# A change to a kernel

A Trainium2 kernel in Tile. Each change is traced through the code before it is run; then its result is given, and at the end why.

## The reference

~~~python
import jax, jax.numpy as jnp
from jax import lax
import numpy as np
D_MODEL = 2048
BATCH = 1
SEQ = 256
DEPTH = 1
DEC_BATCH = 8
DEC_SEQ = 4
PAST_LEN = 2048
PAGE_SIZE = 128
D_MIX = D_MODEL
D_CONV = D_MIX // 2
N_CONV_HEADS = 4
D_POOL = D_MIX - D_CONV
N_POOL_GROUPS = 4
POOL_GROUP_W = D_POOL // N_POOL_GROUPS
POOL_WINDOWS = (2, 4, 8, 16)
POOL_MAX = 16
CONV_W = 31
D_FF = 4 * D_MODEL
D_IN = 2 * D_CONV + D_POOL
EPS = 1e-6
kernel_name = "hymba_style_conformer_conv_multiscale_pool_decoder_step"
def rmsnorm(x, g):
    xf = x.astype(jnp.float32)
    y = xf * lax.rsqrt(jnp.mean(xf * xf, axis=-1, keepdims=True) + EPS)
    return (y * g.astype(jnp.float32)).astype(x.dtype)
def layernorm(x, g, b):
    xf = x.astype(jnp.float32)
    mu = jnp.mean(xf, axis=-1, keepdims=True)
    var = jnp.mean(jnp.square(xf - mu), axis=-1, keepdims=True)
    y = (xf - mu) * lax.rsqrt(var + EPS)
    return (y * g.astype(jnp.float32) + b.astype(jnp.float32)).astype(x.dtype)
def depthwise_causal_conv(u_ext, w, b):
    c = u_ext.shape[-1]
    y = lax.conv_general_dilated(
        u_ext, w[:, None, :].astype(u_ext.dtype), window_strides=(1,), padding="VALID",
        dimension_numbers=("NWC", "WIO", "NWC"), feature_group_count=c)
    return y + b
def multiscale_pool(z_ext, pos0):
    bsz, L, _ = z_ext.shape
    H = POOL_MAX - 1
    T = L - H
    zf = z_ext.astype(jnp.float32).reshape(bsz, L, N_POOL_GROUPS, POOL_GROUP_W)
    cs = jnp.concatenate([jnp.zeros_like(zf[:, :1]), jnp.cumsum(zf, axis=1)], axis=1)
    win = jnp.array(POOL_WINDOWS, dtype=jnp.int32)
    hi = H + 1 + jnp.arange(T, dtype=jnp.int32)
    lo = hi[:, None] - win[None, :]
    g_idx = jnp.arange(N_POOL_GROUPS)[None, :]
    s = cs[:, hi] - cs[:, lo, g_idx]
    pos = pos0 + jnp.arange(T, dtype=jnp.int32)
    cnt = jnp.minimum(win[None, :], pos[:, None] + 1).astype(jnp.float32)
    d = s / cnt[None, :, :, None] - zf[:, H:]
    return d.astype(z_ext.dtype)
def trunk_layer(x, hist_conv, hist_pool, pos0, norm1_g, w_in, b_in, conv_w, conv_b,
                ln_g, ln_b, pool_w, pool_scale, w_out, norm2_g, w_ff1, w_ff2):
    bsz, T, _ = x.shape
    h = rmsnorm(x, norm1_g)
    proj = jnp.einsum("btd,de->bte", h, w_in) + b_in
    a, gate, z = proj[..., :D_CONV], proj[..., D_CONV:2 * D_CONV], proj[..., 2 * D_CONV:]
    u = a * jax.nn.sigmoid(gate)
    u_ext = jnp.concatenate([hist_conv.astype(u.dtype), u], axis=1)
    c = jax.nn.silu(layernorm(depthwise_causal_conv(u_ext, conv_w, conv_b), ln_g, ln_b))
    z_ext = jnp.concatenate([hist_pool.astype(z.dtype), z], axis=1)
    d = multiscale_pool(z_ext, pos0)
    p = jnp.einsum("btgc,gce->btge", d, pool_w).reshape(bsz, T, D_POOL) * pool_scale
    mix = jnp.concatenate([c, p], axis=-1)
    x = x + jnp.einsum("btm,md->btd", mix, w_out)
    h2 = rmsnorm(x, norm2_g)
    f = jnp.square(jax.nn.relu(jnp.einsum("btd,df->btf", h2, w_ff1)))
    x = x + jnp.einsum("btf,fd->btd", f, w_ff2)
    return x, u_ext[:, -(CONV_W - 1):], z_ext[:, -(POOL_MAX - 1):]
def setup_inputs(seed: int = 0) -> dict:
    key = jax.random.key(seed)
    ks = jax.random.split(key, 20)
    n = jax.random.normal
    f32 = jnp.float32
    return {
        "x_prompt": n(ks[0], (BATCH, SEQ, D_MODEL), f32),
        "x_sample": n(ks[1], (DEC_BATCH, DEC_SEQ, D_MODEL), f32),
        "state_conv": 0.5 * n(ks[2], (DEPTH, DEC_BATCH, CONV_W - 1, D_CONV), f32),
        "state_pool": n(ks[3], (DEPTH, DEC_BATCH, POOL_MAX - 1, D_POOL), f32),
        "norm1_g": 1.0 + 0.02 * n(ks[4], (DEPTH, D_MODEL), f32),
        "w_in": n(ks[5], (DEPTH, D_MODEL, D_IN), f32) * D_MODEL ** -0.5,
        "b_in": 0.02 * n(ks[6], (DEPTH, D_IN), f32),
        "conv_w": n(ks[7], (DEPTH, CONV_W, D_CONV), f32) * CONV_W ** -0.5,
        "conv_b": 0.02 * n(ks[8], (DEPTH, D_CONV), f32),
        "ln_g": 1.0 + 0.02 * n(ks[9], (DEPTH, D_CONV), f32),
        "ln_b": 0.02 * n(ks[10], (DEPTH, D_CONV), f32),
        "pool_w": n(ks[11], (DEPTH, N_POOL_GROUPS, POOL_GROUP_W, POOL_GROUP_W), f32) * POOL_GROUP_W ** -0.5,
        "pool_scale": 1.0 + 0.1 * n(ks[12], (DEPTH, D_POOL), f32),
        "w_out": n(ks[13], (DEPTH, D_MIX, D_MODEL), f32) * D_MIX ** -0.5,
        "norm2_g": 1.0 + 0.02 * n(ks[14], (DEPTH, D_MODEL), f32),
        "w_ff1": n(ks[15], (DEPTH, D_MODEL, D_FF), f32) * D_MODEL ** -0.5,
        "w_ff2": n(ks[16], (DEPTH, D_FF, D_MODEL), f32) * D_FF ** -0.5,
        "norm_f": 1.0 + 0.02 * n(ks[17], (D_MODEL,), f32),
    }
def reference(x_prompt, x_sample, state_conv, state_pool, norm1_g, w_in, b_in, conv_w, conv_b,
              ln_g, ln_b, pool_w, pool_scale, w_out, norm2_g, w_ff1, w_ff2, norm_f):
    xp, xs = x_prompt, x_sample
    conv_p, pool_p, conv_s, pool_s = [], [], [], []
    zc = jnp.zeros((BATCH, CONV_W - 1, D_CONV), x_prompt.dtype)
    zp = jnp.zeros((BATCH, POOL_MAX - 1, D_POOL), x_prompt.dtype)
    for l in range(DEPTH):
        params = (norm1_g[l], w_in[l], b_in[l], conv_w[l], conv_b[l], ln_g[l], ln_b[l],
                  pool_w[l], pool_scale[l], w_out[l], norm2_g[l], w_ff1[l], w_ff2[l])
        xp, cp, pp = trunk_layer(xp, zc, zp, 0, *params)
        xs, cs_, ps_ = trunk_layer(xs, state_conv[l], state_pool[l], PAST_LEN, *params)
        conv_p.append(cp); pool_p.append(pp); conv_s.append(cs_); pool_s.append(ps_)
    y_prompt = rmsnorm(xp, norm_f)
    y_sample = rmsnorm(xs, norm_f)
    new_conv_prompt = jnp.stack(conv_p, axis=0)
    new_pool_prompt = jnp.stack(pool_p, axis=0)
    new_conv_sample = jnp.stack(conv_s, axis=0)
    new_pool_sample = jnp.stack(pool_s, axis=0)
    return (y_prompt, y_sample, new_conv_prompt, new_pool_prompt, new_conv_sample, new_pool_sample)
_drawn_inputs = setup_inputs
def setup_inputs(seed=0):
    import zlib
    import numpy as np
    out = dict(_drawn_inputs(seed))
    spreads = {}
    factors = {'conv_b': 3.792, 'ln_g': 6.448, 'ln_b': 7.948, 'norm2_g': 3.435, 'norm_f': 2.812}
    for name, (base, spread) in spreads.items():
        noise = np.random.default_rng([zlib.crc32(name.encode()), seed]).standard_normal(out[name].shape)
        drawn = base * np.exp(spread * noise) if base else spread * noise
        out[name] = __import__('jax').numpy.asarray(drawn.astype(out[name].dtype))
    for name, factor in factors.items():
        out[name] = (out[name] * factor).astype(out[name].dtype)
    return out
~~~

## The kernel

This version passes the check below.

~~~python
import itertools
from contextlib import ExitStack, contextmanager
import concourse.bass as bass
import concourse.tile as tile
from concourse import mybir
from concourse._compat import with_exitstack
from concourse.masks import make_identity
F32 = mybir.dt.float32
F32R = mybir.dt.float32r
AF = mybir.ActivationFunctionType
ALU = mybir.AluOpType
AX = mybir.AxisListType
PSUM = bass.MemoryType.PSUM
P = 128
D = 2048
SEQ = 256
NB, NS = 8, 4
T = SEQ + NB * NS
TB = T // 3
DC = DP = 1024
DFF = 8192
CW = 31
CH = CW - 1
PH = 15
EPS = 1e-6
KT = D // P
N8 = DC // P
WINDOWS = (2, 4, 8, 16)
FCH = 2048
US = CH + NS
UO = CH + SEQ
UL = UO + NB * US
ZS = PH + NS
ZO = PH + SEQ
ZL = ZO + NB * ZS
LATER = 1000000
SEQUENCE = [("conv", 0), ("conv", 1), ("conv", 2), ("conv", 3)]
for _g in range(4):
    SEQUENCE += [("pool", 3 - _g), ("conv", 4 + _g)]
GROUPS = (3, 2, 1, 0)
def weight_blocks():
    for kind, i in SEQUENCE:
        cols = (i * P, DC + i * P) if kind == "conv" else (2 * DC + 2 * i * P, 2 * DC + (2 * i + 1) * P)
        for r in range(0, D, 1024):
            yield "w_in", r, cols
    yield "pool_w", 0, (0, P)
    for r in (DC, 0):
        for c in range(0, D, 256):
            yield "w_out", r, (c, c + P)
    for ch in range(0, DFF, FCH):
        for c in range(ch, ch + FCH, 256):
            for r in range(0, D, 1024):
                yield "w_ff1", r, (c, c + P)
        for c in range(0, D, 256):
            for r in range(ch, ch + FCH, 1024):
                yield "w_ff2", r, (c, c + P)
SHARE = {"first": 2, "second": 4, "conv": 7, "pool": 5, "pool_w": 3, "w_out": 6}
VEC = (("norm1_g", 16), ("b_in", 24), ("conv_b", 8), ("ln_g", 8), ("ln_b", 8), ("pool_scale", 8), ("norm2_g", 16), ("norm_f", 16))
OFF, NV = {}, 0
for _k, _n in VEC:
    OFF[_k] = NV
    NV += _n
CWO = NV
NV += N8 * CW
@with_exitstack
def trunk_kernel(ctx: ExitStack, tc: tile.TileContext, io):
    nc = tc.nc
    const = ctx.enter_context(tc.tile_pool(name="const", bufs=1))
    rowp = ctx.enter_context(tc.tile_pool(name="rowp", bufs=4))
    wraw = ctx.enter_context(tc.tile_pool(name="wraw", bufs=3))
    wspl = ctx.enter_context(tc.tile_pool(name="wspl", bufs=4))
    actp = ctx.enter_context(tc.tile_pool(name="actp", bufs=40))
    tmpp = ctx.enter_context(tc.tile_pool(name="tmpp", bufs=8))
    prdp = ctx.enter_context(tc.tile_pool(name="prdp", bufs=2))
    acc = ctx.enter_context(tc.tile_pool(name="acc", bufs=4, space=PSUM))
    cvp = ctx.enter_context(tc.tile_pool(name="cvp", bufs=2, space=PSUM))
    msp = ctx.enter_context(tc.tile_pool(name="msp", bufs=2, space=PSUM))
    seen = {}
    def nm(s):
        seen[s] = seen.get(s, 0) + 1
        return f"{s}{seen[s]}"
    @contextmanager
    def later(by=LATER):
        tc.cur_priority += by
        yield
        tc.cur_priority -= by
    def row(name):
        return rowp.tile([P, T], F32, name=nm(name), tag="row")
    def act(name, **kw):
        return actp.tile([P, T], F32R, name=nm(name), **(kw or {"tag": "act"}))
    def tmp(name, n=T, tag="tmp", bufs=6):
        return tmpp.tile([P, n], F32, name=nm(name), tag=tag, bufs=bufs)
    def ms(name, n=512):
        return msp.tile([P, n], F32, name=nm(name), tag="ms", padded_shape=[P, 512])
    def f32(t):
        return t[:].bitcast(F32)
    def samples(ap, n):
        return ap.rearrange("p (b t) -> p b t", t=n)
    vec = const.tile([P, NV], F32, name="vec")
    xT = const.tile([P, KT, T], F32, name="xT")
    u_all = const.tile([P, N8, UL], F32, name="u_all")
    z_all = const.tile([P, N8, ZL], F32, name="z_all")
    def v(key, j):
        return vec[:, OFF[key] + j : OFF[key] + j + 1]
    blocks = iter(range(io["w"].shape[0]))
    def load(cuts=((0, 8),), x_cuts=()):
        raw = wraw.tile([P, 8, 256], F32, name=nm("wr"), tag="wr")
        src = io["w"][next(blocks)]
        for j, (k0, k1) in enumerate(cuts):
            if j < len(x_cuts):
                a, b = x_cuts[j]
                nc.sync.dma_start(xT[:, a:b, :], io["xT"][:, a:b, :])
            nc.sync.dma_start(raw[:, k0:k1, :], src[:, k0:k1, :])
        return raw
    nc.sync.dma_start(vec[:, 0:CWO], io["vec"][:, 0:CWO])
    raw0 = load(((0, 2), (2, 4), (4, 8)), ((0, 2), (2, 4), (4, 8)))
    raw1 = load(((0, 4), (4, 8)), ((8, 12), (12, 16)))
    nc.sync.dma_start(vec[:, CWO:NV], io["vec"][:, CWO:NV])
    ones = const.tile([P, P], F32, name="ones")
    nc.vector.memset(ones, 1.0)
    few = const.tile([P, 1], F32, name="few")
    def load_table(func, src):
        nc.scalar.activation(few[: src.shape[0], :], src, func)
    load_table(AF.Sqrt, ones[:, 0:1])
    warm = ms("warm")
    for j in range(10):
        nc.tensor.matmul(warm[:, 0:P], ones, ones, start=True, stop=True)
    ident = const.tile([TB, TB], F32, name="ident")
    make_identity(nc, ident)
    rcnt = const.tile([P, PH], F32, name="rcnt")
    for t in range(PH):
        nc.gpsimd.memset(rcnt[:, t : t + 1], 1.0 / (t + 1))
    nc.gpsimd.memset(u_all[:, :, 0:CH], 0.0)
    def rsqrt_rows(total, scale, after=None):
        pt = ms("pt", 3)
        for j in range(3):
            nc.tensor.matmul(pt[:TB, j : j + 1], total[:, j * TB : (j + 1) * TB], ones[:, 0:1], start=True, stop=True)
        s = [const.tile([TB, 3], F32, name=nm("st")) for _ in range(4)]
        nc.vector.tensor_scalar(s[0], pt[:TB, 0:3], scale, EPS, op0=ALU.mult, op1=ALU.add)
        nc.scalar.activation(s[1], s[0], AF.Sqrt)
        if after is not None:
            load_table(after, s[1][:, 0:1])
        nc.vector.reciprocal(s[2], s[1])
        nc.vector.tensor_tensor(s[3], s[2], s[2], op=ALU.mult)
        nc.vector.scalar_tensor_tensor(out=s[3], in0=s[3], scalar=-0.5, in1=s[0], op0=ALU.mult, op1=ALU.mult)
        nc.vector.scalar_tensor_tensor(out=s[2], in0=s[3], scalar=1.5, in1=s[2], op0=ALU.add, op1=ALU.mult)
        dg = tmp("dg")
        for j in range(3):
            nc.vector.tensor_scalar(dg[:TB, j * TB : (j + 1) * TB], ident, s[2][:, j : j + 1], None, op0=ALU.mult)
        pr = ms("pr")
        nc.tensor.matmul(pr[:, :T], ones[:TB, :], dg[:TB, :], start=True, stop=True)
        return pr
    turn = {"n": 0}
    def split(raw, share=0, cut=4):
        parts = []
        for h in range(2):
            hi = wspl.tile([P, 4, 256], F32R, name=nm("whi"), tag="whi")
            lo = wspl.tile([P, 4, 256], F32R, name=nm("wlo"), tag="wlo")
            turn["n"] += share
            eng = nc.gpsimd if turn["n"] >= 8 else nc.vector
            turn["n"] %= 8
            for k in range(0, 4, cut):
                src = raw[:, 4 * h + k : 4 * h + k + cut, :]
                nc.scalar.copy(hi[:, k : k + cut, :], src)
                eng.tensor_tensor(lo[:, k : k + cut, :], src, hi[:, k : k + cut, :].bitcast(F32), op=ALU.subtract)
            parts.append((hi, lo))
        def get(k, m):
            hi, lo = parts[k // 4]
            return hi[:, k % 4, m * P : (m + 1) * P], lo[:, k % 4, m * P : (m + 1) * P]
        return get
    def gemm(banks, rhs, m_outer=False):
        n = len(rhs)
        gets = ready.pop()
        order = [(k, m) for k in range(n) for m in range(len(banks))]
        if m_outer:
            order.sort(key=lambda km: km[1])
        for k, m in order:
            (xh, xl), b = rhs[k], banks[m][:, :T]
            wh, wl = gets[k // 8](k % 8, m)
            nc.tensor.matmul(b, wh, xh, start=k == 0, stop=False)
            nc.tensor.matmul(b, wh, xl, start=False, stop=False)
            nc.tensor.matmul(b, wl, xh, start=False, stop=k == n - 1)
        ready.extend(itertools.islice(weights, 1))
    def bank2():
        return [acc.tile([P, 512], F32, name=nm("ac"), tag="ac") for _ in range(2)]
    hx = []
    for k in range(KT):
        hh, hl = act("hh"), act("hl")
        nc.scalar.activation(hh, xT[:, k, :], AF.Copy, scale=v("norm1_g", k))
        nc.vector.scalar_tensor_tensor(out=hl, in0=xT[:, k, :], scalar=v("norm1_g", k), in1=f32(hh), op0=ALU.mult, op1=ALU.subtract)
        hx.append((hh, hl))
    korder = [2 * g + m for g in GROUPS for m in range(2)]
    def weight_groups():
        yield [split(raw0, SHARE["first"], 2), split(raw1, SHARE["first"])]
        for j, (kind, _) in enumerate(SEQUENCE[1:]):
            yield [split(load(), SHARE[kind if j else "second"]) for _ in range(2)]
        getp = split(load(), SHARE["pool_w"])
        for g in GROUPS:
            yield [lambda k, m, g=g: getp(2 * g + k, m)]
        for _ in range(8):
            get = split(load(), SHARE["w_out"])
            yield [lambda k, m, get=get: get(korder[k], m)]
        for _ in range(8):
            yield [split(load())]
        for _ in range(2 * DFF // 256):
            yield [split(load()) for _ in range(2)]
    weights = weight_groups()
    ready = [next(weights)]
    ssx = row("ssx")
    scratch = z_all[:].rearrange("p k t -> p (k t)")[:, 0 : 5 * 2 * T].rearrange("p (n k t) -> p n k t", n=5, t=T)
    tot = [scratch[:, 0], scratch[:, 1]]
    used = [False, False]
    for q in range(8):
        xq = xT[:, 2 * q : 2 * q + 2, :]
        a = 0 if q in (0, 2, 4) else 1
        dst = scratch[:, 2 if a == 0 else 3 + q % 2] if used[a] else tot[a]
        if a == 0:
            nc.gpsimd.tensor_tensor(dst, xq, xq, op=ALU.mult)
        else:
            nc.scalar.activation(dst, xq, AF.Square)
        if used[a]:
            (nc.vector if a else nc.gpsimd).tensor_tensor(tot[a], tot[a], dst, op=ALU.add)
        used[a] = True
    nc.vector.tensor_tensor(tot[1], tot[1], tot[0], op=ALU.add)
    nc.vector.tensor_tensor(ssx, tot[1][:, 0, :], tot[1][:, 1, :], op=ALU.add)
    nc.gpsimd.memset(z_all[:, :, 0:PH], 0.0)
    rb = row("rb")
    cs = []
    sum_c = row("sum_c")
    def conv_pair(i):
        nc.sync.dma_start(u_all[:, i, UO:UL], io["hist_c"][:, i, :])
        bk = bank2()
        gemm(bk, hx)
        if i == 0:
            nc.scalar.copy(rb, rsqrt_rows(ssx, 1.0 / D, AF.Sigmoid)[:, :T])
        up = u_all[:, i, 0:UO]
        us = samples(u_all[:, i, UO:UL], US)
        ta, tg = tmp("ta"), tmp("tg")
        nc.vector.tensor_tensor(tg, bk[1][:, :T], rb, op=ALU.mult)
        nc.vector.tensor_tensor(ta, bk[0][:, :T], rb, op=ALU.mult)
        nc.scalar.activation(tg, tg, AF.Sigmoid, bias=v("b_in", 8 + i))
        if i == N8 - 1:
            load_table(AF.Sqrt, tg[:, 0:1])
        for out, a, b in ((up[:, CH:UO], ta[:, :SEQ], tg[:, :SEQ]), (us[:, :, CH:US], samples(ta[:, SEQ:T], NS), samples(tg[:, SEQ:T], NS))):
            nc.vector.scalar_tensor_tensor(out=out, in0=a, scalar=v("b_in", i), in1=b, op0=ALU.add, op1=ALU.mult)
        c = actp.tile([P, T], F32, name=nm("c"), tag="c", bufs=8)
        with later():
            pc = cvp.tile([P, SEQ], F32, name=nm("pc"), tag="cv", padded_shape=[P, 512])
            cwv = vec[:, CWO + i * CW : CWO + (i + 1) * CW]
            nc.vector.tensor_scalar(pc, up[:, 0:SEQ], cwv[:, 0:1], v("conv_b", i), op0=ALU.mult, op1=ALU.add)
            for w in range(1, CW):
                dst = pc if w < CW - 1 else c[:, 0:SEQ]
                nc.vector.scalar_tensor_tensor(out=dst, in0=up[:, w : w + SEQ], scalar=cwv[:, w : w + 1], in1=pc, op0=ALU.mult, op1=ALU.add)
            prd = prdp.tile([P, NB, NS, CW], F32, name=nm("prd"), tag="prd", padded_shape=[P, NB, NS, CW])
            for t in range(NS):
                nc.gpsimd.tensor_tensor(prd[:, :, t, :], us[:, :, t : t + CW], cwv[:, None, :].to_broadcast([P, NB, CW]), op=ALU.mult)
            cso = c[:, SEQ:T]
            nc.vector.tensor_reduce(samples(cso, NS), prd, axis=AX.X, op=ALU.add)
            nc.scalar.activation(cso, cso, AF.Identity, bias=v("conv_b", i))
            if i == 0:
                nc.gpsimd.tensor_copy(sum_c, c)
            else:
                nc.gpsimd.tensor_tensor(sum_c, sum_c, c, op=ALU.add)
        cs.append(c)
    dd = {}
    def pool_group(g):
        nc.sync.dma_start(z_all[:, 2 * g : 2 * g + 2, ZO:ZL], io["hist_p"][:, 2 * g : 2 * g + 2, :])
        bk = bank2()
        gemm(bk, hx)
        for m in range(2):
            i = 2 * g + m
            z = z_all[:, i, :]
            zs = samples(z[:, ZO:ZL], ZS)
            tz = tmp("tz", T, "tz", 2)
            nc.vector.tensor_tensor(tz, bk[m][:, :T], rb, op=ALU.mult)
            nc.scalar.activation(z[:, PH:ZO], tz[:, 0:SEQ], AF.Identity, bias=v("b_in", 16 + i))
            nc.scalar.activation(zs[:, :, PH:ZS], samples(tz[:, SEQ:T], NS), AF.Identity, bias=v("b_in", 16 + i))
            s, w = z, 1
            while w < WINDOWS[g]:
                s2 = tmp("s", ZL, "s", 4)
                nc.gpsimd.tensor_tensor(s2[:, 2 * w - 1 :], s[:, 2 * w - 1 :], s[:, w - 1 : ZL - w], op=ALU.add)
                s, w = s2, 2 * w
            d = tmp("d")
            ss = samples(s[:, ZO:ZL], ZS)
            nc.vector.scalar_tensor_tensor(
                out=d[:, w - 1 : SEQ], in0=s[:, PH + w - 1 : ZO], scalar=1.0 / w, in1=z[:, PH + w - 1 : ZO], op0=ALU.mult, op1=ALU.subtract
            )
            nc.vector.scalar_tensor_tensor(
                out=samples(d[:, SEQ:T], NS), in0=ss[:, :, PH:], scalar=1.0 / w, in1=zs[:, :, PH:], op0=ALU.mult, op1=ALU.subtract
            )
            e = tmp("e", PH, "e", 2)
            nc.vector.tensor_tensor(e[:, 0 : w - 1], s[:, PH : PH + w - 1], rcnt[:, 0 : w - 1], op=ALU.mult)
            nc.vector.tensor_tensor(d[:, 0 : w - 1], e[:, 0 : w - 1], z[:, PH : PH + w - 1], op=ALU.subtract)
            dh, dl = act("dh", tag="p", bufs=16), act("dl", tag="p", bufs=16)
            nc.scalar.copy(dh, d)
            nc.vector.tensor_tensor(dl, d, f32(dh), op=ALU.subtract)
            dd[i] = (dh, dl)
    for kind, i in SEQUENCE:
        (conv_pair if kind == "conv" else pool_group)(i)
    with later(2 * LATER):
        nc.sync.dma_start(io["u_out"], u_all[:, :, UO - CH : UL])
        nc.sync.dma_start(io["z_out"], z_all[:, :, ZO - PH : ZL])
    mixp = {}
    for g in GROUPS:
        bk = bank2()
        gemm(bk, [dd[2 * g], dd[2 * g + 1]])
        for m in range(2):
            i = 2 * g + m
            mh, ml = act("ph"), act("pl")
            nc.scalar.activation(mh, bk[m][:, :T], AF.Copy, scale=v("pool_scale", i))
            nc.vector.scalar_tensor_tensor(out=ml, in0=bk[m][:, :T], scalar=v("pool_scale", i), in1=f32(mh), op0=ALU.mult, op1=ALU.subtract)
            mixp[i] = (mh, ml)
    pmean = ms("pmean")
    nc.tensor.matmul(pmean[:, :T], ones, sum_c, start=True, stop=True)
    mean = row("mean")
    nc.scalar.mul(mean, pmean[:, :T], 1.0 / DC)
    ssc = row("ssc")
    for i in range(N8):
        nc.vector.tensor_tensor(cs[i], cs[i], mean, op=ALU.subtract)
        if i == 0:
            nc.scalar.activation(ssc, cs[i], AF.Square)
        else:
            q = tmp("q")
            nc.scalar.activation(q, cs[i], AF.Square)
            nc.vector.tensor_tensor(ssc, ssc, q, op=ALU.add)
    rl = rsqrt_rows(ssc, 1.0 / DC, AF.Silu)
    mixc = []
    for i in range(N8):
        n = tmp("n")
        nc.vector.tensor_tensor(n, cs[i], rl[:, :T], op=ALU.mult)
        mh, ml = act("mh"), act("ml")
        cc = tmp("cc")
        nc.scalar.activation(cc, n, AF.Silu, bias=v("ln_b", i), scale=v("ln_g", i))
        nc.scalar.copy(mh, cc)
        nc.vector.tensor_tensor(ml, cc, f32(mh), op=ALU.subtract)
        mixc.append((mh, ml))
    for g in range(8):
        bk = bank2()
        gemm(bk, [mixp[k] for k in korder])
        for m in range(2):
            nc.vector.tensor_tensor(xT[:, 2 * g + m, :], xT[:, 2 * g + m, :], bk[m][:, :T], op=ALU.add)
    x1 = []
    ss2 = row("ss2")
    for g in range(8):
        bk = bank2()
        gemm(bk, mixc)
        for m in range(2):
            k = 2 * g + m
            xk = xT[:, k, :]
            nc.vector.tensor_tensor(xk, xk, bk[m][:, :T], op=ALU.add)
            kw = {"tag": "p", "bufs": 16} if k < 8 else {"tag": "c", "bufs": 8} if k >= 12 else {}
            ah, al = act("ah", **kw), act("al", **kw)
            nc.scalar.activation(ah, xk, AF.Copy, scale=v("norm2_g", k))
            nc.vector.scalar_tensor_tensor(out=al, in0=xk, scalar=v("norm2_g", k), in1=f32(ah), op0=ALU.mult, op1=ALU.subtract)
            x1.append((ah, al))
            if k == 0:
                nc.scalar.activation(ss2, xk, AF.Square)
            else:
                q = tmp("q")
                nc.scalar.activation(q, xk, AF.Square)
                nc.gpsimd.tensor_tensor(ss2, ss2, q, op=ALU.add)
    r2 = row("r2")
    ssf = row("ssf")
    for ch in range(DFF // FCH):
        fx = []
        for g in range(FCH // 256):
            bk = bank2()
            gemm(bk, x1)
            if ch == 0 and g == 0:
                nc.scalar.copy(r2, rsqrt_rows(ss2, 1.0 / D)[:, :T])
            for m in range(2):
                t = tmp("t")
                nc.vector.scalar_tensor_tensor(out=t, in0=bk[m][:, :T], scalar=0.0, in1=r2, op0=ALU.max, op1=ALU.mult)
                f = tmp("f")
                nc.scalar.activation(f, t, AF.Square)
                fh, fl = act("fh"), act("fl")
                nc.scalar.copy(fh, f)
                nc.vector.tensor_tensor(fl, f, f32(fh), op=ALU.subtract)
                fx.append((fh, fl))
        last = ch == DFF // FCH - 1
        for g in range(8):
            bk = bank2()
            gemm(bk, fx, m_outer=last and g == 7)
            for m in range(2):
                k = 2 * g + m
                xk = xT[:, k, :]
                nc.vector.tensor_tensor(xk, xk, bk[m][:, :T], op=ALU.add)
                if last:
                    if k == 0:
                        nc.scalar.activation(ssf, xk, AF.Square)
                    else:
                        q = tmp("q")
                        nc.scalar.activation(q, xk, AF.Square)
                        nc.vector.tensor_tensor(ssf, ssf, q, op=ALU.add)
                    nc.scalar.activation(xk, xk, AF.Copy, scale=v("norm_f", k))
    rf = rsqrt_rows(ssf, 1.0 / D)
    for k0, n in ((0, 2), (2, 4), (6, 4), (10, 4), (14, 2)):
        xk = xT[:, k0 : k0 + n, :]
        nc.vector.tensor_tensor(xk, xk, rf[:, None, :T].to_broadcast([P, n, T]), op=ALU.mult)
        nc.sync.dma_start(io["yT"][:, k0 : k0 + n, :], xk)
def kernel(**inputs):
    import numpy as np
    import concourse.bacc as _bacc
    import concourse.tile as _tile
    from concourse import mybir as _mybir
    from concourse.bass_utils import run_bass_kernel_spmd as _run
    a = {k: np.asarray(x) for k, x in inputs.items()}
    def cols(x):
        return x.reshape(-1, P).T
    def history(x, room):
        h = x.shape[1]
        x = np.pad(x, ((0, 0), (0, NS), (0, 0))).reshape(NB, room, N8, P)
        return x.transpose(3, 2, 0, 1).reshape(P, N8, NB * room)
    def block(name, row, cols):
        w = a[name].reshape(-1, a[name].shape[-1])[row : row + 1024]
        w = np.concatenate([w[:, c : c + P] for c in cols], axis=1)
        return w.reshape(8, P, 256).transpose(1, 0, 2)
    conv_w = a["conv_w"][0].reshape(CW, N8, P).transpose(2, 1, 0).reshape(P, N8 * CW)
    x = np.concatenate([a["x_prompt"].reshape(SEQ, D), a["x_sample"].reshape(NB * NS, D)])
    arrays = {
        "vec": np.concatenate([cols(a[k].reshape(-1)) for k, _ in VEC] + [conv_w], axis=1),
        "xT": x.T.reshape(KT, P, T).transpose(1, 0, 2),
        "hist_c": history(a["state_conv"][0], US),
        "hist_p": history(a["state_pool"][0], ZS),
        "w": np.stack([block(*b) for b in weight_blocks()]),
    }
    arrays = {f"in_{k}": np.ascontiguousarray(x) for k, x in arrays.items()}
    outs = {"yT": (P, KT, T), "u_out": (P, N8, UL - UO + CH), "z_out": (P, N8, ZL - ZO + PH)}
    nc = _bacc.Bacc("TRN2", target_bir_lowering=False, num_devices=1)
    io = {k[3:]: nc.dram_tensor(k, x.shape, _mybir.dt.from_np(x.dtype), kind="ExternalInput").ap() for k, x in arrays.items()}
    for k, shape in outs.items():
        io[k] = nc.dram_tensor(f"out_{k}", shape, F32, kind="ExternalOutput").ap()
    with _tile.TileContext(nc, schedule_with_timeline_sim=True) as tc:
        trunk_kernel(tc, io)
    r = _run(nc, [arrays], core_ids=[0]).results[0]
    y = r["out_yT"].transpose(1, 0, 2).reshape(D, T).T
    def state(x, h):
        x = x.transpose(2, 1, 0).reshape(-1, N8 * P)
        return x[None, None, :h], x[h:].reshape(1, NB, h + NS, N8 * P)[:, :, NS:]
    cp, cs = state(r["out_u_out"], CH)
    pp, ps = state(r["out_z_out"], PH)
    return tuple(np.ascontiguousarray(o) for o in (y[:SEQ].reshape(1, SEQ, D), y[SEQ:].reshape(NB, NS, D), cp, pp, cs, ps))
~~~

## The check

Each version is built for the chip and then run in the instruction-level simulator with its race detector on. The run must end, and the outputs must be finite and agree with the reference within bounds. A version can fail by a data race, a semaphore race, a deadlock, NaN or inf, wrong values, a read of memory that it has not written, or a refusal by the build. The simulator fills memory that was never written with NaN and refuses most reads of bytes that still belong to an earlier tile. Tile gives a tile its slot at its first write; tiles of one tag take their slots in the order in which the code first writes them, while other ready work may be reordered; a deadlock over slots is found when the kernel is built.

## Change 1, to the kernel above

~~~diff
--- before.py
+++ after.py
@@ -131,10 +131,11 @@
     for t in range(PH):
         nc.gpsimd.memset(rcnt[:, t : t + 1], 1.0 / (t + 1))
     nc.gpsimd.memset(u_all[:, :, 0:CH], 0.0)
-    def rsqrt_rows(total, scale, after=None):
+    def rsqrt_rows(parts, scale, after=None):
         pt = ms("pt", 3)
         for j in range(3):
-            nc.tensor.matmul(pt[:TB, j : j + 1], total[:, j * TB : (j + 1) * TB], ones[:, 0:1], start=True, stop=True)
+            for n, t in enumerate(parts):
+                nc.tensor.matmul(pt[:TB, j : j + 1], t[:, j * TB : (j + 1) * TB], ones[:, 0:1], start=n == 0, stop=n == len(parts) - 1)
         s = [const.tile([TB, 3], F32, name=nm("st")) for _ in range(4)]
         nc.vector.tensor_scalar(s[0], pt[:TB, 0:3], scale, EPS, op0=ALU.mult, op1=ALU.add)
         nc.scalar.activation(s[1], s[0], AF.Sqrt)
@@ -206,7 +207,6 @@
             yield [split(load()) for _ in range(2)]
     weights = weight_groups()
     ready = [next(weights)]
-    ssx = row("ssx")
     scratch = z_all[:].rearrange("p k t -> p (k t)")[:, 0 : 5 * 2 * T].rearrange("p (n k t) -> p n k t", n=5, t=T)
     tot = [scratch[:, 0], scratch[:, 1]]
     used = [False, False]
@@ -222,8 +222,6 @@
             (nc.vector if a else nc.gpsimd).tensor_tensor(tot[a], tot[a], dst, op=ALU.add)
         used[a] = True
     nc.vector.tensor_tensor(tot[1], tot[1], tot[0], op=ALU.add)
-    nc.vector.tensor_tensor(ssx, tot[1][:, 0, :], tot[1][:, 1, :], op=ALU.add)
-    nc.gpsimd.memset(z_all[:, :, 0:PH], 0.0)
     rb = row("rb")
     cs = []
     sum_c = row("sum_c")
@@ -232,7 +230,8 @@
         bk = bank2()
         gemm(bk, hx)
         if i == 0:
-            nc.scalar.copy(rb, rsqrt_rows(ssx, 1.0 / D, AF.Sigmoid)[:, :T])
+            nc.scalar.copy(rb, rsqrt_rows([tot[1][:, 0, :], tot[1][:, 1, :]], 1.0 / D, AF.Sigmoid)[:, :T])
+            nc.gpsimd.memset(z_all[:, :, 0:PH], 0.0)
         up = u_all[:, i, 0:UO]
         us = samples(u_all[:, i, UO:UL], US)
         ta, tg = tmp("ta"), tmp("tg")
@@ -322,8 +321,9 @@
         else:
             q = tmp("q")
             nc.scalar.activation(q, cs[i], AF.Square)
-            nc.vector.tensor_tensor(ssc, ssc, q, op=ALU.add)
-    rl = rsqrt_rows(ssc, 1.0 / DC, AF.Silu)
+            if i < N8 - 1:
+                nc.vector.tensor_tensor(ssc, ssc, q, op=ALU.add)
+    rl = rsqrt_rows([ssc, q], 1.0 / DC, AF.Silu)
     mixc = []
     for i in range(N8):
         n = tmp("n")
@@ -356,9 +356,10 @@
             if k == 0:
                 nc.scalar.activation(ss2, xk, AF.Square)
             else:
-                q = tmp("q")
-                nc.scalar.activation(q, xk, AF.Square)
-                nc.gpsimd.tensor_tensor(ss2, ss2, q, op=ALU.add)
+                q2 = tmp("q")
+                nc.scalar.activation(q2, xk, AF.Square)
+                if k < KT - 1:
+                    nc.gpsimd.tensor_tensor(ss2, ss2, q2, op=ALU.add)
     r2 = row("r2")
     ssf = row("ssf")
     for ch in range(DFF // FCH):
@@ -367,7 +368,7 @@
             bk = bank2()
             gemm(bk, x1)
             if ch == 0 and g == 0:
-                nc.scalar.copy(r2, rsqrt_rows(ss2, 1.0 / D)[:, :T])
+                nc.scalar.copy(r2, rsqrt_rows([ss2, q2], 1.0 / D)[:, :T])
             for m in range(2):
                 t = tmp("t")
                 nc.vector.scalar_tensor_tensor(out=t, in0=bk[m][:, :T], scalar=0.0, in1=r2, op0=ALU.max, op1=ALU.mult)
@@ -389,12 +390,13 @@
                     if k == 0:
                         nc.scalar.activation(ssf, xk, AF.Square)
                     else:
-                        q = tmp("q")
-                        nc.scalar.activation(q, xk, AF.Square)
-                        nc.vector.tensor_tensor(ssf, ssf, q, op=ALU.add)
+                        qf = tmp("q")
+                        nc.scalar.activation(qf, xk, AF.Square)
+                        if k < KT - 1:
+                            nc.vector.tensor_tensor(ssf, ssf, qf, op=ALU.add)
                     nc.scalar.activation(xk, xk, AF.Copy, scale=v("norm_f", k))
-    rf = rsqrt_rows(ssf, 1.0 / D)
-    for k0, n in ((0, 2), (2, 4), (6, 4), (10, 4), (14, 2)):
+    rf = rsqrt_rows([ssf, qf], 1.0 / D)
+    for k0, n in ((0, 1), (1, 2), (3, 4), (7, 4), (11, 3), (14, 2)):
         xk = xT[:, k0 : k0 + n, :]
         nc.vector.tensor_tensor(xk, xk, rf[:, None, :T].to_broadcast([P, n, T]), op=ALU.mult)
         nc.sync.dma_start(io["yT"][:, k0 : k0 + n, :], xk)
~~~

### Trace

**Step 1. The diff, hunk by hunk.**
- `rsqrt_rows(parts, ...)`: takes a list. For each of three columns of `pt` (tag `ms`, one bank) there are now `len(parts)` matmuls, with `start=n == 0` and `stop` on the last.
- `ssx = row("ssx")` goes: one `row` tile fewer.
- The vector add of the two halves into `ssx` goes, and the gpsimd memset of `z_all[:, :, 0:PH]` leaves this place.
- `conv_pair(0)`: passes `[tot[1][:, 0, :], tot[1][:, 1, :]]`, views of `z_all`, and issues the memset afterwards.
- Layernorm: the add of `q` into `ssc` is skipped at i = 7, and `[ssc, q]` is passed.
- Second norm: `q` becomes `q2`, the gpsimd add is skipped at k = 15, and `[ss2, q2]` is passed.
- Final norm: `qf`, the add is skipped at k = 15, and `[ssf, qf]` is passed.
- Output chunks change from five to six.

**Step 2. The accumulation inside `pt`.** By hand for two parts:
- j = 0, n = 0: start, column 0 gets part 0's sums for rows 0 to 95.
- j = 0, n = 1: no start, column 0 is added to.
- j = 1, n = 0: start again, in the same bank. Then n = 1 on column 1, and the same on column 2.

Does the start of column 1 spoil column 0? The Trainium skill's PSUM page says that a starting matmul clears the written bits, not the data, over the 2 KiB bank on the quadrants written, and that a later non-start matmul overwrites where the bit is clear. Column 0 is complete before column 1 starts, so its cleared bit is never consulted again. M = 96 covers three whole quadrants, so no partial quadrant is involved. In this order the sums are right.

**Step 3. Could that order be changed?** In `[ssc, q]` the first part is ready after the add at i = 6, the second only after the Square at i = 7. If j = 1, n = 0 were issued before j = 0, n = 1, column 0's bit would be clear and the second part would replace the first. The columns are disjoint, so the question is whether anything orders them. Tile's dependencies on PSUM are kept per bank within a tensor. A pair of TensorE instructions in one bank gets queue order, which means the queue keeps the traced order. All six matmuls write one `pt` tile in one bank, so j = 0, n = 1 stays ahead of j = 1, n = 0. The TensorE page says matmuls start and complete in program order, so queue order is enough. It is the access that carries the most weight here.

**Step 4. Operands of the new matmuls.** `tot[1]` is `scratch[:, 1]`, shape [128, 2, 288]. `[:, 0, :]` is [128, 288], and the slice is [128, 96] in fp32 with unit step in SBUF. `ones[:, 0:1]` is [128, 1] fp32. The output is [96, 1] fp32. Every offset is a multiple of 4 bytes. The pass through `q`, `q2` and `qf` gives [128, 288] fp32 tiles. All are legal for TensorE.

**Step 5. Life of `tot[1]` in `z_all`.** The scratch covers flat elements 0 to 2879 of 8 × 423 = 3384; `tot[1]` is 576 to 1151. Writers by trip:
- q = 1: Square writes `tot[1]` directly.
- q = 3, 5, 6, 7: Square writes scratch 4, 4, 3, 4 and vector adds it.
- Last: `tot[1] += tot[0]`.

Who may overwrite it before the matmuls read it? The memset at columns 0 to 14 reaches flat 846 to 860 for k = 2, inside `tot[1]`. It is now written in the code after the `rsqrt_rows` call, so it follows the read as an ordinary write-after-read on `z_all`. Left in its old place it would have destroyed those sums. The other writers are the `hist_p` DMA and the `z` activations in `pool_group`. The first is `("pool", 3)`, fifth in `SEQUENCE`, hence after `conv_pair(0)`. The tracked accesses on the one tile order all of them.

Is the memset early enough for its own readers? `s[:, w - 1 : ZL - w]` in the first `pool_group` is its first reader and stands later in the code. No unwritten read appears.

**Step 6. A wait cycle through gpsimd?** The memset now waits for the `pt` matmuls. Those wait for the vector add of `tot`, which waits for earlier gpsimd squares and adds. Nothing before the `pt` matmuls in the code depends on the memset. The split for the next group, made at the end of `gemm`, is traced before it. The graph stays acyclic.

**Step 7. Names.** `q` is first an integer in `for q in range(8)`. At i = 1 to 7 of the layernorm loop it is rebound to a tile, so at `rsqrt_rows([ssc, q], ...)` it is the i = 7 tile. `ssc` holds i = 0 to 6. Sum: eight squares, each once. `ss2` holds k = 0 to 14 and `q2` holds k = 15. `ssf` and `qf` match; `qf` is squared before the in-place `norm_f` scaling. Inside `rsqrt_rows`, `n` and `t` are local.

**Step 8. Slots.** Tag `tmp` has 6. The held `q` is followed by `dg`, written after `s[2]`, by which time the earlier squares are released. `q2` lives across one `gemm`, which writes no `tmp`; next comes `dg` again. After `qf`, too, comes `dg`. Tag `row`: rb, sum_c, mean, ssc fill four; ss2 is the fifth and waits for a release. `rb` is last read in the final `SEQUENCE` item and `sum_c` at `pmean`, both before the w_out stage. At the end ss2, r2 and ssf are at most three. Slots suffice.

**Step 9. The last chunks.** (0,1), (1,2), (3,4), (7,4), (11,3), (14,2) cover 0, 1–2, 3–6, 7–10, 11–13, 14–15: sixteen columns, none twice. With n = 1 the broadcast goes from [128, 1, 288] to [128, 1, 288], a repeat count of one, and the shapes agree. Vector has only one PSUM input, `rf`.

**Step 10. Weighing.** No fault was found. The removed vector add is replaced by PSUM accumulation in fp32 with the same total. The riskiest new access is the non-start matmul into `pt` between starts in the same bank, closed by `stop=n == len(parts) - 1` ending each column's group before the next start, in kept queue order. The second is the late read of `tot[1]`, closed by the memset standing after the `rsqrt_rows` call. The expectation is that the run ends with values within bounds.

Verdict before the run: it passes the check (chance of passing: 88 in 100).

### Result

The version passed the check.

## Why change 1 passed

A near version gave wrong values:

~~~text
output 0 (1, 256, 2048): relative error 2.192e-06 (under 2e-2 is asked for); farthest at (0, 248, 696): -2.4908950328826904 for -2.49092435836792
output 1 (8, 4, 2048): relative error 1.117e-01 (under 2e-2 is asked for); farthest at (6, 2, 1002): -0.6213999390602112 for -2.6693053245544434
output 2 (1, 1, 30, 1024): relative error 9.221e-07 (under 2e-2 is asked for); farthest at (0, 0, 4, 426): -2.6963133811950684 for -2.696319341659546
output 3 (1, 1, 15, 1024): relative error 8.336e-07 (under 2e-2 is asked for); farthest at (0, 0, 2, 225): -2.6266510486602783 for -2.626657724380493
[cut]
~~~

From that version to this one:

~~~diff
--- before.py
+++ after.py
@@ -223,5 +223,4 @@
         used[a] = True
     nc.vector.tensor_tensor(tot[1], tot[1], tot[0], op=ALU.add)
-    nc.gpsimd.memset(z_all[:, :, 0:PH], 0.0)
     rb = row("rb")
     cs = []
@@ -233,4 +232,5 @@
         if i == 0:
             nc.scalar.copy(rb, rsqrt_rows([tot[1][:, 0, :], tot[1][:, 1, :]], 1.0 / D, AF.Sigmoid)[:, :T])
+            nc.gpsimd.memset(z_all[:, :, 0:PH], 0.0)
         up = u_all[:, i, 0:UO]
         us = samples(u_all[:, i, UO:UL], US)
~~~

The easiest place to break is `nc.gpsimd.memset(z_all[:, :, 0:PH], 0.0)`, because the sums of squares live in `z_all` through `scratch`. `tot[1]` holds flat elements 576 to 1151 of each partition, and row 2's first 15 columns are 846 to 860. That is columns 270 to 284 of `tot[1][:, 0, :]`, or sample tokens 14 to 28: batch 3, step 2 through batch 7, step 0.

Before the change, `ssx` was taken ahead of the memset, so the zeros fell on dead data. Now the matmuls read `tot[1]` itself. The memset stands after `rsqrt_rows([tot[1][:, 0, :], tot[1][:, 1, :]], ...)`, so Tile orders it after those reads as a write-after-read, and ahead of the first `pool_group`, which needs the zeros.

The near version has the memset right after the last `tot` add. Tile keeps that order too, so half the squares vanish for those 15 tokens and their first norm comes out too large. Its message fits: output 1 is wrong, farthest at (6, 2), which is token 26, while the prompt outputs 0, 2 and 3 agree. Nothing raced; the traced order was itself wrong. The rule comes from the code's overlapping addresses and traced order.

The partial sums in `pt` also hold, since each column's group ends before the next start.

The trace in hindsight. The forecast was right. Step 5 decided it: recounted, flat 846 to 860 does lie inside 576 to 1151, and the near version's run confirms its remark that the old place "would have destroyed those sums". Step 5 stopped short of naming the tokens hit, 14 to 28. Steps 2 and 3, on starts clearing bits in one bank, are borne out in the simulator by the right values; no chip run is shown. The pass also settles the slot doubts of step 8 and the cycle doubt of step 6. No step rested on left-out lines.

To carry over. When a change makes a consumer read scratch in place instead of a copy, list every later write to the tile that hosts the scratch, convert it to flat offsets, and check that each stands after the new read in the code.
